# A change to a kernel

A Trainium2 kernel in raw Bass. Each change is traced through the code before it is run; then its result is given, and at the end why.

## The inputs

From the reference program:

~~~python
D_MODEL = 1024
BATCH = 1
SEQ = 256
DEPTH = 2
N_MIXERS = 2
CONV_WIDTH = 3
HEAD_DIM = 64
N_Q_HEADS = D_MODEL // HEAD_DIM
N_KV_HEADS = 4
GROUP = N_Q_HEADS // N_KV_HEADS
WINDOW = 128
BLOCK = 128
D_FF = ((8 * D_MODEL // 3 + 255) // 256) * 256
QKV_WIDTH = (N_Q_HEADS + 2 * N_KV_HEADS) * HEAD_DIM
N_CONV_LAYERS = (DEPTH + 1) // 2
N_ATTN_LAYERS = DEPTH // 2
EPS = 1e-6
A_Q_HEADS = 8
A_KV_HEADS = 2
A_BLOCK = 128
ROPE_THETA = 10000.0
B_HEADS = 8
GRID_W = 64
NA_MAX_KH = 8
NA_KW = 16
NA_QBLOCK_W = 16
NA_SPAN_W = 2 * NA_KW
A_Q_DIM = A_Q_HEADS * HEAD_DIM
A_KV_DIM = A_KV_HEADS * HEAD_DIM
B_DIM = B_HEADS * HEAD_DIM
ATTN_IN = A_Q_DIM + 2 * A_KV_DIM + 3 * B_DIM
ATTN_OUT = A_Q_DIM + B_DIM
SSM_D_INNER = 2 * D_MODEL
SSM_HEAD_DIM = 64
SSM_HEADS = SSM_D_INNER // SSM_HEAD_DIM
SSM_GROUPS = 8
SSM_STATE = 128
SSM_CONV = 5
SSM_CHUNK = 128
SSM_CONV_DIM = SSM_D_INNER + 2 * SSM_GROUPS * SSM_STATE
SSM_IN = SSM_D_INNER + SSM_CONV_DIM + 2 * SSM_HEADS
LN_EPS = 1e-5
def setup_inputs(seed=0):
    out = dict(first_inputs(seed))
    for name, value in second_inputs(seed + 1).items():
        if name != "x":
            out[name + "_2"] = value
    return out
def setup_inputs(seed=0):
    import zlib
    import numpy as np
    out = dict(_drawn_inputs(seed))
    spreads = {}
    factors = {'attn_q_gain': 4.981,
     'attn_k_gain': 4.91,
     'attn_sinks': 24.669,
     'attn_sink_2': 56.764,
     'attn_rpb_2': 6.652,
     'ssm_conv_b_2': 5.511,
     'ssm_D_2': 6.99,
     'ssm_norm_w_2': 3.208}
    for name, (base, spread) in spreads.items():
        noise = np.random.default_rng([zlib.crc32(name.encode()), seed]).standard_normal(out[name].shape)
        drawn = base * np.exp(spread * noise) if base else spread * noise
        out[name] = __import__('jax').numpy.asarray(drawn.astype(out[name].dtype))
    for name, factor in factors.items():
        out[name] = (out[name] * factor).astype(out[name].dtype)
    return out
~~~

## The kernel

This version passes the check below. Parts that the changes do not touch are left out, as marked.

~~~python
import math
from contextlib import ExitStack
import numpy as np
import concourse.bass as bass
from concourse import mybir
F32 = mybir.dt.float32
F32R = mybir.dt.float32r
ALU = mybir.AluOpType
ACT = mybir.ActivationFunctionType
AX = mybir.AxisListType.X
P = 128
T = 256
MT = T // P
D = 1024
KT = D // P
SLOTS = 3
CHUNK = 2048
WIDE = CHUNK // KT
# ... lines 19 to 38 left out
    def up(self, *key):
        self.n += 1
        assert self.at.setdefault(key, self.n) == self.n, key
        return self.sem, 1
# ... lines 43 to 54 left out
def build(nc, A):
    ctx = ExitStack()
    with ctx:
# ... lines 58 to 74 left out
        act, act_at = place("act", [P, 2, KT, T], F32R)
        acthi, actlo = act[:, 0, :, :], act[:, 1, :, :]
        mixhi, mixhi_at = place("mixhi", [P, 2 * KT, T], F32R)
        mixlo, mixlo_at = place("mixlo", [P, 2 * KT, T], F32R)
# ... lines 79 to 87 left out
        ps = ctx.enter_context(nc.psum_tensor("ps", [P, 8, 512], F32))
# ... lines 89 to 96 left out
        q_t = (place("q_hi", [P, 8, T], F32R, offset=shared + 18432)[0], mixlo[:, 0:KT, :])
# ... lines 98 to 139 left out
        def w8(t):
            return t[:, :].rearrange("p (k n) -> p k n", k=KT)
        def w4(t):
            return t[:, :].rearrange("p (k n) -> p k n", k=KT // 2)
# ... lines 144 to 147 left out
        PIECES = {"conv": 2, "ffn0": 2, "swa": 2, "ffn1": 2, "na": 2, "mlp0": 2, "ssm": 4, "mlp1": 2}
        RMS, LN = ("conv", "ffn0", "swa"), ("na", "mlp0", "ssm", "mlp1")
        stats = {}
        for name, pieces in PIECES.items():
            if name in RMS:
                stats[name] = scratch(MT * (pieces + 1))
            elif name in LN:
                stats[name] = scratch(MT * pieces * 6)
        stats["in"] = scratch(5)
        IN_PARTS = (slice(0, 2), slice(2, 5))
        NORM_OF = ["in", "conv", "ffn0", "swa", "ffn1", "na", "mlp0", "ssm", "mlp1"]
# ... lines 159 to 175 left out
        multiplied, part, turned = signal("multiplied"), signal("part_multiplied"), signal("acts_turned")
# ... lines 177 to 189 left out
        added, stat, summed, scaled = (signal(n) for n in ("added", "stat", "summed", "scaled"))
# ... lines 191 to 224 left out
        def ssm_out(half, n):
            return SSM + 25 + 4 * half + n
# ... lines 227 to 240 left out
                            sink=ROW["sinks2"] + 4 * g, bias=lambda w: window_)
            return dict(m=m, nk=2, g=g, q=2 * g, k=lambda u: 2 + 2 * (g - 2) + u // 2,
                        v=lambda u: 1792 + (4 * (g - 2) + u) * HD, out=2 * g, sink=None, bias=lambda w: rpb_tile(m, g - 2)[:, w, :])
        GROUP = {"swa": swa_group, "na": na_group}
        N_GROUPS = 8
        QKV_COLS = {"swa": (D, 0, 256, 512, 768, D + 256), "na": tuple(range(0, QKV2, WIDE))}
        QKV_BANKS = {"swa": tuple((SWA + n) % SLOTS for n in range(5)) + (6,),
                     "na": tuple((NA + n) % SLOTS for n in range(7)) + (6, 7)}
        SCORES_AFTER = {"swa": (3, 4), "na": (5, 6)}
        def score_bank(n):
            return 2 * (n % 2) if n < 6 else 2
        def part_of(ap, m, d):
            return ap[:, 64 * m + 32 * d:64 * m + 32 * d + 32]
        def head_cols(ap, m, d, g):
            return part_of(ap, m, d)[:, 4 * g:4 * g + 4]
        def group_cols(ring, g, m):
            return spread(ring[:, g // 2 % 2, m, 4 * HD * (g % 2):], [HD, 4], [1, HD])
        dt, a, edge = (ssm_small[:, n, :] for n in range(3))
        dt_v = h[:, 0, 512:640]
        dt_t = h[:, 0, 768:768 + T]
        ln_dt, capped_dt, less_dt = (h[:, 1, n * P:(n + 1) * P] for n in range(3))
        CONV_STEP = {0: 0, 1: 1, 3: 2, 4: 3}
        ITEM_STEP = {1: 0, 2: 1, 4: 2, 5: 3}
        def turn_place(half, k):
            if half == 0:
                return (TOP, 1, 2)[k % 3], 0
            return ((2, 0), (2, T), (TOP, 0), (TOP, T), (4, 0), (5, 0), (6, 0), (7, 0))[k]
        def turned_with(half, k):
# ... lines 269 to 275 stand in the diff
        def conv_tile(G, j):
            return (4 * G, 4 * G + 2, 16 + 2 * G, 24 + 2 * G)[j]
        def conv_dest(G, j):
            return (xs_t[:, G % 2, 0:2, :], xs_t[:, G % 2, 2:4, :], bc_t[:, 0:2, :], bc_t[:, 2:4, :])[j]
        def item(n):
            return n // MT, n % MT
        def sp_program(e):
            e.dma_start(x[:, 0, :], A["x"][0, 0:P, :]).then_inc(const_landed[X_IN[0]], 16)
            def load(c, halves):
                if c == 1:
                    e.wait_ge(raw_landed[0], 32)
                if c >= SLOTS:
                    e.wait_ge(*split(c - SLOTS))
                for dst, src in halves:
                    e.dma_start(dst, src).then_inc(raw_landed[c % SLOTS], 16)
            def columns(c, w, first):
                a_, b_ = w8(raw[c % SLOTS]), w.rearrange("(k p) n -> p k n", p=P)[:, :, first:first + WIDE]
                load(c, [(a_[:, 0:4, :], b_[:, 0:4, :]), (a_[:, 4:8, :], b_[:, 4:8, :])])
            def half_rows(c, w, n):
                a_ = w4(raw[c % SLOTS])
                b_ = w.rearrange("(k p) n -> p k n", p=P)[:, 4 * (n % 2):4 * (n % 2) + 4, 512 * (n // 2):512 * (n // 2) + 512]
                load(c, [(a_[:, 2 * k:2 * k + 2, :], b_[:, 2 * k:2 * k + 2, :]) for k in range(2)])
            def down(c, w, t):
                a_ = w2(raw[c % SLOTS])
                load(c, [(a_[:, k, :], w[t * 2 * P + k * P:t * 2 * P + (k + 1) * P, :]) for k in range(2)])
            def gate_up(c, w, t, q):
                a_ = raw[c % SLOTS][:, :].rearrange("p (k g n) -> p g k n", k=KT, g=2)
                b_ = w.rearrange("(k p) n -> p k n", p=P)
# ... lines 304 to 348 left out
            for half in range(2):
                for n in range(4):
                    columns(ssm_out(half, n), w_out[KT * P * half:KT * P * (half + 1), :], n * WIDE)
            mlp(MLP1, 1)
            for m in range(MT):
                for j in range(2):
                    e.wait_ge(*scaled(8, m, j))
# ... lines 356 to 359 left out
        def pe_program(e):
# ... lines 361 to 367 left out
            def feature_products(s, ks=range(KT), fs=range(2)):
                hi, lo = w8(whi[s]), w8(wlo[s])
                for f in fs:
                    out, cols = ps[:, s, f * T:(f + 1) * T], slice(f * P, (f + 1) * P)
                    for k in ks:
                        e.matmul(out, hi[:, k, cols], acthi[:, k, :], start=k == 0 and f == fs[0], stop=False, skip_group_check=True)
                        e.matmul(out, hi[:, k, cols], actlo[:, k, :], start=False, stop=False, skip_group_check=True)
                        last = e.matmul(out, lo[:, k, cols], acthi[:, k, :], start=False, stop=k == KT - 1, skip_group_check=True)
                return last
            def wide_high(s, b, ks=range(KT), m=0, opens=True, fs=(0, 1)):
                hi, tile = w8(whi[s]), slice(m * P, (m + 1) * P)
                for f in fs:
                    out = ps[:, b + f, :].rearrange("p (a n) -> p a n", a=2)[:, :, tile]
                    for k in ks:
                        last = e.matmul(out, hi[:, k, f * P:(f + 1) * P], act[:, :, k, tile], start=k == 0 and opens, stop=False,
                                        skip_group_check=True)
                return last
            def wide_low(s, b, fs=(0, 1)):
                lo = w8(wlo[s])
                for f in fs:
                    for k in range(KT):
                        last = e.matmul(ps[:, b + f, 0:T], lo[:, k, f * P:(f + 1) * P], act[:, 0, k, :], start=False,
                                        stop=k == KT - 1, skip_group_check=True)
                return last
            def wide_rounded(s, b):
                hi = w8(whi[s])
                for f in range(2):
                    for k in range(KT):
                        e.matmul(bank2(b + f), hi[:, k, f * P:(f + 1) * P], act[:, :, k, :], start=k == 0, stop=False,
                                 skip_group_check=True)
            def token_products(s, xhi, xlo, place_of, m, ks=range(KT), opens=True, passes=(0, 1, 2)):
                hi, lo = w8(whi[s]), w8(wlo[s])
                out = place_of(m)
                for k in ks:
                    xh, xl = (v[:, k, m * P:(m + 1) * P] for v in (xhi, xlo))
                    for n, (x_, w_) in enumerate(((xh, hi), (xh, lo), (xl, hi))):
                        if n in passes:
                            last = e.matmul(out, x_, w_[:, k, :], start=opens and k == n == 0, stop=k == KT - 1 and n == passes[-1],
# ... lines 406 to 417 left out
            def feature_chunk(c):
# ... lines 419 to 421 left out
                feature_products(s).then_inc(*multiplied.up(c))
            def wide_chunk(c, i):
# ... lines 424 to 429 left out
                wide_low(s, b).then_inc(*multiplied.up(c))
                free[b] = free[b + 1] = joined(c)
            def first_chunk():
# ... lines 433 to 441 left out
                wide_low(CONV, 0).then_inc(*multiplied.up(CONV))
                free[0] = free[1] = joined(CONV)
            def token_chunk(c, bank=None, between=()):
# ... lines 445 to 451 left out
                token_products(s, acthi, actlo, bank_of(b), 1, opens=False).then_inc(*multiplied.up(c))
            def turn_input():
                keep_warm(24)
                for m in range(MT):
                    for b in range(4):
                        if b % 2 == 0:
                            e.wait_ge(*scaled(0, m, b // 2))
# ... lines 459 to 463 left out
            def turn_tile(n, m, js=(0, 1)):
                src = h if n in (1, 2, 3) else x
                for j in js:
                    if n == 4:
                        e.wait_ge(*added("ffn1", m, j))
                    else:
                        e.wait_ge(*scaled(n, m, j))
# ... lines 471 to 473 left out
            def first_wide_chunks(n, c):
# ... lines 475 to 489 left out
                for i in range(3):
                    s, b = (c + i) % SLOTS, banks[i]
                    for j in range(2):
                        if i == 0:
                            e.wait_ge(*act_lo(n, 1, j))
                        wide_high(s, b, range(4 * j, 4 * j + 4), m=1, opens=False)
                    e.wait_ge(*split(c + i))
                    wide_low(s, b).then_inc(*multiplied.up(c + i))
                    if i < 2:
                        free[b] = free[b + 1] = joined(c + i)
            def first_token_chunks(n, c):
# ... lines 501 to 514 left out
                for j in range(2):
                    e.wait_ge(*act_lo(n, 1, j))
                    last = token_products(s, acthi, actlo, bank_of(s), 1, range(4 * j, 4 * j + 4), opens=False)
                last.then_inc(*multiplied.up(c))
                token_products(s2, acthi, actlo, bank_of(s2), 1, passes=(0, 2), opens=False)
                e.wait_ge(*split(c + 1))
                for m in range(MT):
                    last = token_products(s2, acthi, actlo, bank_of(s2), m, passes=(1,), opens=False)
                last.then_inc(*multiplied.up(c + 1))
            def project(st, c0, n_norm, piece_ready, begun=False):
                take(0)
                if not begun:
# ... lines 527 to 532 left out
                    last.then_inc(*multiplied.up(c0))
# ... lines 534 to 537 left out
                row_products((c0 + 1) % SLOTS, 1, 0, 0).then_inc(*part.up(st, 0, 0))
# ... lines 539 to 542 left out
                last.then_inc(*part.up(st, 0, 1))
# ... lines 544 to 546 left out
                last.then_inc(*multiplied.up(c0 + 1))
                take(3)
                row_products((c0 + 2) % SLOTS, 0, 3, 1).then_inc(*multiplied.up(c0 + 2))
# ... lines 550 to 553 left out
                last.then_inc(*multiplied.up(c0 + 3))
# ... lines 555 to 564 left out
            def last_downs(st, c, t, hidden, n_norm):
                turn_at = {2: {(1, 1, 1): 0, (2, 0, 0): 1}, 4: {(0, 1, 1): 0, (1, 0, 1): 1}, 6: {(2, 0, 0): 0, (2, 0, 1): 1}, 8: {}}[n_norm]
                for i in range(3):
                    e.wait_ge(*split(c + i))
                    e.wait_ge(*hidden[i])
                    for n in range(2):
                        last = down_tile((c + i) % SLOTS, (t + i) % 3, 0, n)
                        if i == 2:
                            last.then_inc(*part.up(st, 0, n))
                    if i == 0:
                        down_tile(c % SLOTS, t % 3, 1, 0)
                for i in range(3):
                    for n in range(i == 0, 2):
                        for k in range(2):
                            last = down_tile((c + i) % SLOTS, (t + i) % 3, 1, n, (k,))
                            if n == k == 1:
                                last.then_inc(*multiplied.up(c + i))
                            elif i == 2 and k == 1:
                                last.then_inc(*part.up(st, 1, 0))
# ... lines 584 to 597 left out
            def ffn(st, c0, norm):
                last = D_FF // 256 - 1
                first_wide_chunks(norm, c0)
                for t in range(1, last + 1):
# ... lines 602 to 604 left out
                    if d is not None and t < last:
# ... lines 606 to 608 left out
                        down_products(c % SLOTS, d % 3, joined(c0 + 2) if d == 0 else None).then_inc(*multiplied.up(c))
                last_downs(st, c0 + 30, last - 2, [hid_lo(st, last - 2 + i, 1) for i in range(3)], norm + 1)
            def mlp(st, c0, norm):
                last = D_FF2 // 256 - 1
                first_wide_chunks(norm, c0)
                for t in range(2, last + 1):
# ... lines 615 to 621 left out
                    down_products(c % SLOTS, d % 3, joined(c0 + 2) if d == 0 else None).then_inc(*multiplied.up(c))
# ... lines 623 to 658 left out
            def attend(st, c0, first, beside):
# ... lines 660 to 696 left out
                project_group(1, 1).then_inc(*multiplied.up(c0))
# ... lines 698 to 749 left out
            def ssm():
# ... lines 751 to 760 left out
                token_products(sz, acthi, actlo, bank_of(sz), 0, passes=(1,), opens=False)
                turn_tile(6, 1)
                for j in range(2):
                    e.wait_ge(*act_lo(6, 1, j))
                    last = token_products(sz, acthi, actlo, bank_of(sz), 1, range(4 * j, 4 * j + 4), opens=False)
                last.then_inc(*multiplied.up(SSM))
                free[sz] = z_gated(0)
                wide_high(s, s - 1, m=1, opens=False, fs=(1,))
                e.wait_ge(*split(SSM_DT))
                wide_low(s, s - 1, (1,)).then_inc(*multiplied.up(SSM_DT))
# ... lines 771 to 827 left out
                    for d in range(2):
                        last = e.matmul(out[d], exp_rows(g // 2, 2 * m + d), exp_col[g % 2][:, 2 * m + d, :, :], start=False, stop=True,
                                        skip_group_check=True)
                    last.then_inc(*cum_summed.up(n))
                def outputs(n):
                    (g, m), par = item(n), n % 2
                    bank = 6 + par
                    e.wait_ge(*xdec_made(n))
                    e.wait_ge(*gram_copied(g))
                    if n == 1:
                        e.wait_ge(*parts_kept())
                    if n >= 2:
                        e.wait_ge(*summed_y(n - 2))
                    e.matmul(ps[:, bank, 4 * HD:8 * HD], gram_all[:, g % 2, (2 - m) * P:(3 - m) * P],
                             xdec[:, par, :, :].rearrange("p u n -> p (u n)"), start=True, stop=True).then_inc(*crossed.up(n))
                    e.wait_ge(*made(n))
                    for u in range(4):
                        last = e.matmul(ps[:, bank, u * HD:(u + 1) * HD], weight[:, par, u, :],
                                        xs[:, g // 2 % 2, m, (4 * (g % 2) + u) * HD:(4 * (g % 2) + u + 1) * HD],
                                        start=True, stop=True)
                    last.then_inc(*inner.up(n))
                def turn_y(half, k):
                    b, c = turn_place(half, k)
                    for m in range(MT):
                        last = e.transpose(ps[:, b, c + m * P:c + (m + 1) * P], y[:, m, (KT * half + k) * P:(KT * half + k + 1) * P], ident)
                    last.then_inc(*y_turned.up(half, k))
                def out_products(half, n, m, ks=range(KT)):
# ... lines 855 to 861 stand in the diff
                            last = e.matmul(out_place(n, m), p_, w_[:, k, :], start=opens and k == q == 0,
                                            stop=half == 1 and k == KT - 1 and q == 2, skip_group_check=True)
                    return last
                for G in range(4):
                    for k in range(6):
                        c = ssm_step(G, k) if (G, k) != (0, 2) else None
                        n = 4 * (G - 1) + ITEM_STEP[k] if G and k in ITEM_STEP else None
                        if n is not None:
                            decays(n)
                        if k == 3 and G:
                            make_gram(2 * G - 1)
                        if k in CONV_STEP:
                            feature_chunk(c)
                            free[c % SLOTS] = windowed(G, CONV_STEP[k], 1)
                        elif c is not None:
                            token_chunk(c)
                            free[c % SLOTS] = z_gated(2 * G + k // 3)
                        if k == 0 and G:
                            make_gram(2 * G - 2)
                        if n is not None:
                            outputs(n)
                        if G == 0 and k == 0:
                            turn_dt()
                        if G == 0 and k == 4:
                            make_edge()
                        if G == 0 and k == 5:
                            turn_parts()
# ... lines 889 to 897 left out
                e.wait_ge(*split(ssm_out(0, 0)))
                for k in range(KT):
                    e.wait_ge(*y_lo(0, k))
                    out_products(0, 0, 0, (k,))
                    if k + 3 < KT:
                        turn_y(0, k + 3)
                make_gram(6)
                out_products(0, 0, 1).then_inc(*multiplied.up(ssm_out(0, 0)))
                outputs(12)
                make_gram(7)
                decays(13)
                e.wait_ge(*split(ssm_out(0, 1)))
                out_products(0, 1, 0)
                e.wait_ge(*y_scaled(2))
                e.wait_ge(*gram_copied(7))
                for k in range(4):
                    turn_y(1, k)
                out_products(0, 1, 1).then_inc(*multiplied.up(ssm_out(0, 1)))
                outputs(13)
                for n in (2, 3):
                    decays(12 + n)
                    if n == 2:
                        e.wait_ge(*y_lo(1, 3))
                    e.wait_ge(*split(ssm_out(0, n)))
                    out_products(0, n, 0)
                    out_products(0, n, 1).then_inc(*multiplied.up(ssm_out(0, n)))
                    outputs(12 + n)
                for n in range(2):
                    e.wait_ge(*split(ssm_out(1, n)))
                    for m in range(MT):
                        out_products(1, n, m, range(4))
                e.wait_ge(*y_scaled(3))
                for k in range(4, KT):
                    turn_y(1, k)
                for k in range(4, KT):
# ... lines 933 to 950 stand in the diff
            keep_warm(24)
            e.wait_ge(const_landed[IDENT_IN], 16)
            turn_input()
            first_chunk()
            for n in range(1, 12):
                wide_chunk(CONV + n, n)
            project("conv", CONV + 12, 1, lambda p: mix_lo(p))
            ffn("ffn0", FFN0, 1)
            swa()
            ffn("ffn1", FFN1, 3)
            na()
            mlp("mlp0", MLP0, 5)
            ssm()
            mlp("mlp1", MLP1, 7)
        def act_program(e):
            def hi(c):
                if c >= N_CHUNKS:
                    return
                s = c % SLOTS
                e.wait_ge(raw_landed[s], 32 * (c // SLOTS + 1))
                if c >= SLOTS:
                    e.wait_ge(*multiplied(c - SLOTS))
                e.activation(whi[s][:, :], raw[s][:, :], ACT.Copy).then_inc(*rounded.up(c))
            def square(st, m, piece):
                if st not in RMS:
                    return
                n = D // PIECES[st]
                cols, at_ = slice(piece * n, (piece + 1) * n), m * (PIECES[st] + 1) + piece
                e.wait_ge(*added(st, m, piece))
                e.activation(h[:, m, cols], x[:, m, cols], ACT.Square, scale=1.0 / math.sqrt(D),
                             accum_out=stats[st][:, at_:at_ + 1]).then_inc(*squared.up(st, m, piece))
# ... lines 982 to 993 left out
            def next_stage(n, st, c, projected=False):
                for piece in range(2):
                    square(st, 0, piece)
                if st != "ssm":
                    hi(c)
                if projected:
# ... lines 1000 to 1005 left out
                if not projected:
# ... lines 1007 to 1011 left out
            def load_rows(n, *vs):
                if n in (2, 6, 8):
                    e.wait_ge(*scaled(n - 1, 1, 1))
                for k, v in enumerate(vs):
                    e.dma_start(lnrow[:, k, :], v.rearrange("(a d) -> a d", a=1).to_broadcast([P, D])).then_inc(rows_landed[n], 16)
            def copy_low(c, i, before):
                e.wait_ge(*multiplied(c))
# ... lines 1019 to 1033 left out
            def project(st, c0, norm):
# ... lines 1035 to 1037 left out
                next_stage(norm, st, c0 + 4, projected=True)
# ... lines 1039 to 1108 left out
            def swa(c0):
                exps, turn, mix = attend("swa")
                def copy(n):
                    first = QKV_COLS["swa"][n]
                    e.wait_ge(*multiplied(c0 + n))
# ... lines 1114 to 1150 left out
            def na(c0):
                exps, turn, mix = attend("na")
                def copy(n):
                    first = QKV_COLS["na"][n]
                    e.wait_ge(*multiplied(c0 + n))
# ... lines 1156 to 1188 left out
            def ssm():
                def z_gate(n):
                    c = ssm_step(n // 2, 2 + 3 * (n % 2))
                    e.wait_ge(*multiplied(c))
# ... lines 1193 to 1199 left out
                e.wait_ge(*multiplied(SSM_DT))
                e.activation(dt_t, ps[:, SSM_DT % SLOTS, T:2 * T], ACT.Copy).then_inc(*low_copied.up(SSM_DT))
                def window_chunk(i, G, j):
                    q, c, first_tile = i % 2, ssm_step(G, (0, 1, 3, 4)[j]), conv_tile(G, j)
                    e.wait_ge(*multiplied(c))
# ... lines 1205 to 1244 left out
                def make_cols(part):
                    if part == 0:
                        e.wait_ge(*parts_kept())
                    for u in range(4):
                        last = e.activation(exp_col[part][:, :, u, :], parts_t, ACT.Identity, scale=column("sum_head", 4 * part + u), bias=column("less_head", 4 * part + u))
                    last.then_inc(*cols_made.up(part))
# ... lines 1251 to 1280 left out
                def turn_y(half, k):
                    b, c = turn_place(half, k)
                    e.wait_ge(*y_turned(half, turned_with(half, k)))
                    e.activation((acthi, mixhi)[half][:, k, :], ps[:, b, c:c + T], ACT.Copy,
                                 scale=column("ssm_norm", KT * half + k)).then_inc(*y_hi.up(half, k))
# ... lines 1286 to 1355 left out
                for k in range(KT):
# ... lines 1357 to 1362 left out
                hi(ssm_out(0, 0) + 2)
# ... lines 1364 to 1369 left out
                hi(ssm_out(0, 1) + 2)
                for n in (2, 3):
# ... lines 1372 to 1374 left out
                    hi(ssm_out(0, n) + 2)
                    square_y(11 + n)
                hi(ssm_out(1, 0) + 2)
# ... lines 1378 to 1380 left out
                for k in range(4, KT):
                    turn_y(1, k)
                for n in (1, 2):
                    hi(ssm_out(1, n) + 2)
                next_stage(7, "ssm", MLP1)
# ... lines 1386 to 1409 left out
            ssm()
            load_rows(8, A["ln2_g_2"][1], A["ln2_b_2"][1])
            mlp("mlp1", MLP1)
        def dve_program(e):
# ... lines 1414 to 1419 left out
            def add(st, src, m, piece):
                n = D // PIECES[st]
                v, at_ = x[:, m, piece * n:(piece + 1) * n], m * PIECES[st] + piece
                if st in LN:
                    e.scalar_tensor_tensor(out=v, in0=v, scalar=ALPHA, in1=src, op0=ALU.mult, op1=ALU.add).then_inc(*added.up(st, m, piece))
                    e.wait_ge(*added(st, m, piece))
                    e.bn_stats(stats[st][:, 6 * at_:6 * at_ + 6], v).then_inc(*stat.up(st, m, piece))
                else:
                    e.tensor_tensor(v, src, v, ALU.add).then_inc(*added.up(st, m, piece))
            def input_norm():
                def mean(m):
# ... lines 1431 to 1435 left out
                    e.tensor_reduce(mean_square[0][:, m:m + 1], stats["in"][:, IN_PARTS[m]], AX, ALU.add).then_inc(*summed.up(0, m))
                e.wait_ge(const_landed[X_IN[1]], 16)
                half = x[:, 1, 512:D]
                e.tensor_tensor_reduce(out=h[:, 1, 512:D], in0=half, in1=half, scale=1.0 / D, scalar=0.0, op0=ALU.mult, op1=ALU.add,
# ... lines 1440 to 1442 left out
                for m in range(MT):
                    e.wait_ge(*rms_made(0, m))
                    for j in range(2):
                        cols = slice(512 * j, 512 * j + 512)
                        e.tensor_scalar(h[:, m, cols], x[:, m, cols], rms[0][:, m:m + 1], None, ALU.mult).then_inc(*scaled.up(0, m, j))
# ... lines 1448 to 1455 left out
            def scale(n, m):
                st = NORM_OF[n]
                r = rms[n][:, m:m + 1]
                if n < 4:
# ... lines 1460 to 1462 left out
                    e.tensor_reduce(mean_square[n][:, m:m + 1], stats[st][:, m * width:(m + 1) * width], AX,
                                    ALU.add).then_inc(*summed.up(n, m))
# ... lines 1465 to 1467 left out
                    for j in range(2):
                        cols = slice(512 * j, 512 * j + 512)
                        e.scalar_tensor_tensor(out=h[:, m, cols], in0=x[:, m, cols], scalar=r, in1=lnrow[:, 0, cols],
                                               op0=ALU.mult, op1=ALU.mult).then_inc(*scaled.up(n, m, j))
                else:
                    width = 6 * PIECES[st]
                    e.wait_ge(*stat(st, m, PIECES[st] - 1))
                    e.bn_aggr(mean_var[n][:, 2 * m:2 * m + 2], stats[st][:, m * width:(m + 1) * width]).then_inc(*averaged.up(n, m))
                    e.wait_ge(*averaged(n, m))
                    e.tensor_scalar(mean[n][:, m:m + 1], mean_var[n][:, 2 * m + 1:2 * m + 2], LN_EPS, None, ALU.add).then_inc(*summed.up(n, m))
                    e.wait_ge(*summed(n, m))
                    if m == 0:
                        e.wait_ge(rows_landed[n], 32)
                    halves = [x[:, m, 512 * j:512 * j + 512] for j in range(2)]
                    for j, v in enumerate(halves):
                        e.scalar_tensor_tensor(out=v, in0=v, scalar=mean_var[n][:, 2 * m:2 * m + 1],
                                               in1=lnrow[:, 0, 512 * j:512 * j + 512], op0=ALU.subtract,
                                               op1=ALU.mult).then_inc(*centred.up(n, m, j))
                    e.wait_ge(*rms_made(n, m))
                    for j, v in enumerate(halves):
                        e.wait_ge(*centred(n, m, j))
                        e.scalar_tensor_tensor(out=v, in0=v, scalar=r, in1=lnrow[:, 1, 512 * j:512 * j + 512],
                                               op0=ALU.mult, op1=ALU.add).then_inc(*scaled.up(n, m, j))
            def make_acts(n, m, js=(0, 1)):
                for j in js:
                    e.wait_ge(*act_hi(n, m, j))
                    e.tensor_tensor(actlo[:, 4 * j:4 * j + 4, m * P:(m + 1) * P], turn_bank(m, j).rearrange("p (k n) -> p k n", k=4),
                                    f32(acthi[:, 4 * j:4 * j + 4, m * P:(m + 1) * P]), ALU.subtract).then_inc(*act_lo.up(n, m, j))
            def next_stage(n, c, sum_tile, projected=False):
                sum_tile(0)
                if n != 4:
                    scale(n, 0)
                if n == 8:
# ... lines 1501 to 1514 stand in the diff
                lo(c + 1)
            def conv(c0):
                for j in range(4):
                    c = c0 + 3 * j
                    lo(c + 2)
                    join(c, 3 * j)
                    lo(c + 3)
                    if j == 0:
                        e.wait_ge(*cleared())
                    join(c + 1, 3 * j + 1)
                    e.wait_ge(*joined(c + 1))
                    e.tensor_tensor(u_sb[:, :, 2:T + 2], sum_sb[:, (j + 1) % 2, :, :], sum_sb[:, j % 2, :, :], ALU.mult).then_inc(*u_made.up(j))
                    for n in range(3):
                        for f in range(2):
                            w = column("conv_w", (2 - n) * KT + 2 * j + f)
                            src = u_sb[:, f, 2 - n:2 - n + T]
                            if n == 0:
                                if f == 0:
                                    e.wait_ge(*u_made(j))
                                e.tensor_scalar(y_sb[:, f, :], src, w, None, ALU.mult).then_inc(*tap.up(j, n, f))
                            else:
                                e.wait_ge(*tap(j, n - 1, f))
                                e.scalar_tensor_tensor(out=y_sb[:, f, :], in0=src, scalar=w, in1=y_sb[:, f, :],
                                                       op0=ALU.mult, op1=ALU.add).then_inc(*tap.up(j, n, f))
                    lo(c + 4)
                    join(c + 2, 3 * j + 2)
                    e.wait_ge(*joined(c + 2))
# ... lines 1542 to 1545 left out
            def join(c, i):
                b = up_bank(c, i)
                e.wait_ge(*low_copied(c))
                e.tensor_tensor(sum_sb[:, i % 2, :, :], ps[:, b:b + 2, 0:T], low_sb[:, i % 2, :, :], ALU.add).then_inc(*joined.up(c))
            def project(st, c0, norm):
# ... lines 1551 to 1553 left out
                def sum_tile(m, pieces=(0, 1)):
                    for n in pieces:
                        if m == 0:
                            e.wait_ge(*part(st, 0, n))
                        else:
                            e.wait_ge(*multiplied(c0 + 1 + 2 * n))
                        add(st, ps[:, 2 * n + m, :], m, n)
                next_stage(norm, c0 + 4, sum_tile, projected=True)
            def down_sums(st, c):
                def sum_tile(m, pieces=(0, 1)):
                    for n in pieces:
                        if m == n == 1:
                            e.wait_ge(*multiplied(c))
                        else:
                            e.wait_ge(*part(st, m, n))
                        add(st, ps[:, ACC + 2 * m + n, :], m, n)
                return sum_tile
# ... lines 1571 to 1617 left out
            def attend(st):
                def weigh(n):
# ... lines 1620 to 1633 left out
                    for w in range(4):
                        last = e.tensor_tensor_reduce(out=p4[:, w, :], in0=s4[:, w, :], in1=g["bias"](w), scale=SCALE, scalar=-3e38,
                                                      op0=ALU.add, op1=ALU.max, accum_out=neg[:, w:w + 1])
# ... lines 1637 to 1640 left out
                    else:
# ... lines 1642 to 1648 left out
                        e.tensor_tensor(sunk4, sink, neg4, ALU.add).then_inc(*topped.up(st, n, 1))
                def normalise(n):
# ... lines 1651 to 1655 left out
                    if g["sink"] is not None:
                        e.tensor_tensor(den, den, es, ALU.add).then_inc(*weigh_step.up(st, n, "den"))
# ... lines 1658 to 1668 left out
            def head_sum(n):
                e.wait_ge(*head_squared(n))
                e.tensor_reduce(spread(head_total[n], [4, MT], [1, 4]), spread(head_squares[:, 0, :], [4 * HD, MT], [HD, 4], [1, HD]),
                                AX, ALU.add).then_inc(*head_summed.up(n))
# ... lines 1673 to 1720 left out
            def near_bias(m):
# ... lines 1722 to 1724 left out
                for g in (1, 0):
# ... lines 1726 to 1728 left out
                    e.scalar_tensor_tensor(out=rpb_tile(m, g).rearrange("p u (a n) -> p u a n", a=4), in0=mirrored, scalar=1 / SCALE,
                                           in1=near, op0=ALU.mult, op1=ALU.add).then_inc(*near_biased.up(m, g))
            def rope():
                half = HD // 2
                e.wait_ge(*copied("na", 2))
                for m in range(MT):
# ... lines 1735 to 1746 left out
                    e.tensor_tensor(spread(probs[:, m, 3, :], [2 * HD, 2], [HD, 2], [1, HD]),
                                    spread(v[:, 512:], [HD, 2], [0, 2], [1, HD]),
                                    spread(rot[:, 512:], [HD, 2], [0, 2], [1, HD]), ALU.add)
                    e.tensor_tensor(v[:, 0:512], v[:, 0:512], rot[:, 0:512], ALU.add).then_inc(*roped.up(m))
# ... lines 1751 to 1782 left out
            def ssm():
# ... lines 1784 to 1786 left out
                e.tensor_tensor(dt_t, ps[:, SSM_DT % SLOTS, 0:T], dt_t, ALU.add).then_inc(*joined.up(SSM_DT))
# ... lines 1788 to 1792 left out
                def bias_dt():
                    e.wait_ge(*dt_turned())
                    e.wait_ge(const_landed[ROWS_IN], 16)
                    e.tensor_tensor(two(dt_v), spread(ps[:, SSM_DT % SLOTS, T + 64:], [P, 2], [1, 64]),
                                    over_m(rows[:, ROW["dt_bias"]:]), ALU.add).then_inc(*dt_step.up("biased"))
                    e.wait_ge(*dt_step("biased"))
                    e.scalar_tensor_tensor(out=e_, in0=dt_v, scalar=-1.0, in1=dt_v, op0=ALU.mult, op1=ALU.min).then_inc(*dt_step.up("minus_abs"))
                def log_ratio():
                    e.wait_ge(*dt_act("exp"))
                    e.tensor_scalar(u_, e_, 1.0, None, ALU.add).then_inc(*dt_step.up("one_plus"))
# ... lines 1803 to 1806 left out
                    e.scalar_tensor_tensor(out=u_, in0=u_, scalar=-1.0, in1=same, op0=ALU.add, op1=ALU.add).then_inc(*dt_step.up("less"))
                    e.wait_ge(*dt_step("less"))
                    e.reciprocal(u_, u_).then_inc(*dt_step.up("inverse"))
                def make_dt():
# ... lines 1811 to 1813 left out
                    e.tensor_tensor(u_, u_, same, ALU.add).then_inc(*dt_step.up("mended"))
# ... lines 1815 to 1817 left out
                    e.scalar_tensor_tensor(out=dt, in0=dt_v, scalar=0.0, in1=u_, op0=ALU.max, op1=ALU.add).then_inc(*dt_step.up("dt"))
# ... lines 1819 to 1823 left out
                def conv_taps(G, k, ts=(0, 1, 3, 4)):
                    j = CONV_STEP[k]
                    i, q, first_tile = 4 * G + j, j % 2, conv_tile(G, j)
                    for t in ts:
# ... lines 1828 to 1831 left out
                        for f in range(2):
                            w = column("ssm_conv_w", t * 32 + first_tile + f)
                            last = e.scalar_tensor_tensor(out=taps[:, q, f, :], in0=window[:, q, f, t:t + T], scalar=w,
                                                          in1=taps[:, q, f, :], op0=ALU.mult, op1=ALU.add)
# ... lines 1836 to 1840 left out
                def make_parts():
                    def part(t):
                        return spread(exp_parts[:, 0, 0, t, :], [32, 16], [1, 8])
                    sums, less = (v.rearrange("p (a n) -> p a n", n=8) for v in (ps[:, TOP, P:2 * P], less_dt))
                    e.tensor_copy(part(0), sums)
# ... lines 1846 to 1848 left out
                    e.tensor_tensor(part(1), sums, f32(part(0)), ALU.subtract)
                    e.tensor_copy(part(2), less).then_inc(*parts_step.up("rounded"))
                    e.wait_ge(*parts_step("rounded"))
                    e.tensor_tensor(part(3), less, f32(part(2)), ALU.subtract).then_inc(*parts_step.up("split"))
                def make_rows(p):
                    if p == 0:
                        e.wait_ge(*parts_kept())
                    for dst, src in ((exp_row[p], parts_t),) if p < 3 else ((exp_row_last[0], parts_t[:, 0:2, :]),
                                                                            (exp_row_last[1], parts_t[:, 2:4, :])):
                        last = e.tensor_scalar(dst[:, :, :], src, column("less_of_pair", p), column("sum_of_pair", p), ALU.mult, ALU.add)
                    last.then_inc(*rows_made.up(p))
                def decays(n):
# ... lines 1861 to 1865 left out
                    e.tensor_tensor(out, decay[:, par, 0, :], decay[:, par, 1, :], ALU.add).then_inc(*decays_added.up(n))
# ... lines 1867 to 1870 left out
                def outputs(n):
# ... lines 1872 to 1881 left out
                    e.tensor_tensor(carried[:, par, :, :], carried[:, par, :, :], skipped[:, par, :, :], ALU.add).then_inc(*carry.up(n, 1))
                    e.wait_ge(*carry(n, 1))
                    e.tensor_tensor(carried[:, par, :, :], half(0), carried[:, par, :, :], ALU.add).then_inc(*summed_y.up(n))
                def turn_y(half, k):
# ... lines 1886 to 1888 left out
                    e.scalar_tensor_tensor(out=lo_part[:, k, :], in0=ps[:, b, c:c + T], scalar=column("ssm_norm", KT * half + k),
# ... lines 1890 to 1927 left out
                    lo(ssm_step(G, 4) + 2)
                    if G == 0:
                        make_rows(0)
                    conv_taps(G, 4, (0, 1))
                    if G:
                        decays(n0 + 3)
                    conv_taps(G, 4, (3, 4))
                    if G:
                        outputs(n0 + 2)
                        make_rows(G)
                outputs(11)
                for k in range(KT):
                    turn_y(0, k)
                lo(ssm_step(3, 5) + 2)
                decays(12)
                lo(ssm_out(0, 0) + 2)
                outputs(12)
                decays(13)
                for k in range(4):
                    turn_y(1, k)
                lo(ssm_out(0, 1) + 2)
                outputs(13)
                for n in (2, 3):
                    decays(12 + n)
                    lo(ssm_out(0, n) + 2)
                    outputs(12 + n)
                for k in range(4, KT):
# ... lines 1955 to 1970 stand in the diff
            lo(1)
            conv(CONV)
            project("conv", CONV + 12, 1)
            ffn("ffn0", FFN0)
            swa(SWA)
            ffn("ffn1", FFN1)
            na(NA)
            mlp("mlp0", MLP0)
            ssm()
            mlp("mlp1", MLP1)
        def pool_program(e):
            def rsqrt(key, total, n, count, eps, mean_, out):
                e.tensor_scalar(mean_, total, 1.0 / n, eps, ALU.mult, ALU.add).then_inc(*mean_made.up(*key))
                e.wait_ge(*mean_made(*key))
                e.tensor_tensor(out, mean_, minus_half[:, 0:count], ALU.pow).then_inc(*rms_made.up(*key))
            def rms_norm(n):
                for m in range(MT):
                    e.wait_ge(*summed(n, m))
                    e.tensor_tensor(rms[n][:, m:m + 1], mean_square[n][:, m:m + 1], minus_half[:, 0:1], ALU.pow).then_inc(*rms_made.up(n, m))
            def lo(c):
                s = c % SLOTS
                e.wait_ge(*rounded(c))
                e.tensor_tensor(wlo[s][:, :], raw[s][:, :], f32(whi[s][:, :]), ALU.subtract).then_inc(*split_by_pool.up(c))
            def layer_norm(n):
                for m in range(MT):
# ... lines 1996 to 2001 stand in the diff
                    (g, m), par = item(n), n % 2
                    src, c = (0, 32) if m == 1 else (1, 96)
                    if n == 0:
                        e.wait_ge(*edge_scaled())
                    e.wait_ge(*xs_copied(g // 2, 1))
                    if n >= 2:
                        e.wait_ge(*crossed(n - 2))
                    e.tensor_tensor(xdec[:, par, :, :], group_cols(xs, g, src), spread(edge[:, c + 4 * g:], [1, 4], [0, HD]),
                                    ALU.mult).then_inc(*xdec_made.up(n))
                    if n >= 2:
                        e.wait_ge(*summed_y(n - 2))
                    e.tensor_tensor(skipped[:, par, :, :], group_cols(xs, g, m), spread(rows[:, ROW["skip"] + 4 * g:], [1, 4], [0, HD]),
                                    ALU.mult).then_inc(*skip_made.up(n))
                def gate_y(n):
                    (g, m), par = item(n), n % 2
                    e.wait_ge(*summed_y(n))
                    e.wait_ge(*z_gated(g))
                    e.tensor_tensor(spread(y[:, m, 4 * HD * g:], [HD, 4], [1, HD]), carried[:, par, :, :], group_cols(z, g, m),
                                    ALU.mult).then_inc(*y_gated.up(n))
                def norm_pair(G):
                    e.wait_ge(*y_squared(4 * G + 3))
                    rsqrt(("pair", G), totals[:, 4 * G:4 * G + 4], 4 * HD, 4, 1e-5, pair_mean[G], pair_rms[G])
                    e.wait_ge(*rms_made("pair", G))
                    for m in range(MT):
                        v = spread(y[:, m, 8 * HD * G:], [4 * HD, 2], [1, 4 * HD])
                        last = e.tensor_tensor(v, v, spread(pair_rms[G][:, m:], [2, 2], [0, 4 * HD]), ALU.mult)
                    last.then_inc(*y_scaled.up(G))
# ... lines 2029 to 2076 left out
            e.wait_ge(*scaled(2, 1, 1))
# ... lines 2078 to 2085 left out
            e.wait_ge(*scaled(3, 1, 1))
            rpb = A["rpb"]
            (sh, _), (sr, _), _ = rpb.ap
            for n in (1, 2, 3, 0):
                m, g = divmod(n, 2)
                if n == 0:
                    e.wait_ge(*multiplied(FFN1 + 32))
# ... lines 2093 to 2099 left out
            ssm()
# ... lines 2101 to 2131 left out
PAR, PAR_N = spans([("norm_mixer0", KT), ("conv_w", 3 * KT), ("q_gain", 1), ("k_gain", 1), ("ssm_conv_w", SSM_TAPS * 32),
# ... lines 2133 to 2155 left out
    half = HD // 2
# ... lines 2157 to 2162 left out
def head_columns():
    part, head = np.arange(P) // 8 % 4, np.arange(P) % 8
    of_head = head[:, None] == np.arange(8)[None, :]
    of_pair = np.arange(P)[:, None] // 32 == np.arange(4)[None, :]
    is_sum, is_less = part[:, None] < 2, part[:, None] >= 2
# ... lines 2168 to 2194 left out
~~~

## The check

Each version is built for the chip and then run in the instruction-level simulator with its race detector on. The run must end, and the outputs must be finite and agree with the reference within bounds. A version can fail by a data race, a semaphore race, a deadlock, NaN or inf, wrong values, a read of memory that it has not written, or a refusal by the build. The simulator fills memory that was never written with NaN and refuses most reads of bytes that still belong to an earlier tile.

## Change 1, to the kernel above

~~~diff
--- before.py
+++ after.py
@@ -269,7 +269,7 @@
             return k | 1 if half == 1 and k < 4 else k
         def out_place(n, m):
             if n < 2:
-                return ps[:, n, m * T:(m + 1) * T]
+                return ps[:, m, n * T:(n + 1) * T]
             return ps[:, (2, 3)[m], (n - 2) * T:(n - 1) * T]
         def turn_bank(m, j):
             return ps[:, ACC + 2 * m + j, :]
@@ -855,7 +855,7 @@
                     c = ssm_out(half, n)
                     hi, lo = (w8(w[c % SLOTS]) for w in (whi, wlo))
                     hi_part, lo_part = ((acthi, actlo), (mixhi, mixlo))[half]
-                    opens = half == 0 and (m == 0 if n < 2 else n == 2)
+                    opens = half == 0 and n % 2 == 0
                     for k in ks:
                         xh, xl = (v[:, k, m * P:(m + 1) * P] for v in (hi_part, lo_part))
                         for q, (p_, w_) in enumerate(((xh, hi), (xh, lo), (xl, hi))):
@@ -933,18 +933,18 @@
                     e.wait_ge(*y_lo(1, k))
                     out_products(1, 0, 0, (k,))
                 out_products(1, 0, 1, range(4, KT)).then_inc(*multiplied.up(ssm_out(1, 0)))
-                for m in range(MT):
-                    last = out_products(1, 1, m, range(4, KT))
-                last.then_inc(*multiplied.up(ssm_out(1, 1)))
+                out_products(1, 1, 0, range(4, KT)).then_inc(*part.up("ssm", 0, 1))
                 for n in (2, 3):
                     e.wait_ge(*split(ssm_out(1, n)))
                     last = out_products(1, n, 0)
                 last.then_inc(*part.up("ssm", 0, 3))
+                out_products(1, 1, 1, range(4, KT)).then_inc(*multiplied.up(ssm_out(1, 1)))
                 out_products(1, 2, 1).then_inc(*multiplied.up(ssm_out(1, 2)))
-                out_products(1, 3, 1, range(4))
+                out_products(1, 3, 1, range(2))
                 turn_tile(7, 0, (0,))
-                out_products(1, 3, 1, range(4, 8)).then_inc(*multiplied.up(ssm_out(1, 3)))
+                out_products(1, 3, 1, range(2, 4))
                 turn_tile(7, 0, (1,))
+                out_products(1, 3, 1, range(4, KT)).then_inc(*multiplied.up(ssm_out(1, 3)))
                 free[0] = free[1] = added("ssm", 1, 1)
                 free[2], free[3] = added("ssm", 0, 3), added("ssm", 1, 3)
             e.wait_ge(*zeroed())
@@ -1501,14 +1501,16 @@
                     sum_tile(1)
                     scale(n, 1)
                     return
-                if projected or n == 7:
+                if projected:
                     sum_tile(1, (0,))
+                if n == 7:
+                    sum_tile(1, (0, 1))
                 if n not in POOL_SPLITS:
                     lo(c)
                 if n == 6:
                     sum_tile(1, (0,))
                 make_acts(n, 0)
-                sum_tile(1, (1,) if projected or n in (6, 7) else (0, 1))
+                sum_tile(1, (2, 3) if n == 7 else (1,) if projected or n == 6 else (0, 1))
                 if n != 4:
                     scale(n, 1)
                 make_acts(n, 1)
@@ -1955,16 +1957,13 @@
                     turn_y(1, k)
                 lo(ssm_out(1, 0) + 2)
                 lo(ssm_out(1, 1) + 2)
-                for n in range(2):
-                    e.wait_ge(*multiplied(ssm_out(1, n)))
-                    for m in range(MT):
-                        add("ssm", out_place(n, m), m, n)
-                def sum_tile(m, pieces=(0, 1)):
-                    for n in (2 + piece for piece in pieces):
-                        if m == 0:
-                            e.wait_ge(*part("ssm", 0, 3))
-                        else:
-                            e.wait_ge(*multiplied(ssm_out(1, 3)))
+                def sum_tile(m, pieces=(0, 1, 2, 3)):
+                    for n in pieces:
+                        if n % 2 == 0:
+                            if m == 0:
+                                e.wait_ge(*part("ssm", 0, n + 1))
+                            else:
+                                e.wait_ge(*multiplied(ssm_out(1, n + 1)))
                         add("ssm", out_place(n, m), m, n)
                 next_stage(7, MLP1, sum_tile)
             input_norm()
@@ -1996,6 +1995,7 @@
                     e.wait_ge(*summed(n, m))
                     e.tensor_tensor(rms[n][:, m:m + 1], mean[n][:, m:m + 1], minus_half[:, 0:1], ALU.pow).then_inc(*rms_made.up(n, m))
                     if m == 0 and n in POOL_SPLITS:
+                        e.wait_ge(*scaled(n, 0, 1))
                         lo(POOL_SPLITS[n])
             def ssm():
                 def prepare(n):
~~~

### Trace

1. The hunks in order:
- `out_place` for n < 2 moves from bank n, columns m*T, to bank m, columns n*T.
- `opens` becomes `half == 0 and n % 2 == 0`.
- The PE tail gets a new `part` key ("ssm", 0, 1). `multiplied(ssm_out(1, 1))` moves after `part("ssm", 0, 3)`. The last product is split 2/2/4 around two transposes.
- DVE `next_stage` for n == 7 now sums tile 1 as (0, 1), then (2, 3).
- DVE `ssm` loses its up-front adds, and `sum_tile` covers four pieces.
- Pool `layer_norm` waits `scaled(n, 0, 1)` before its `lo`.

2. Layout. T = 256 and a bank holds 512 fp32. Bank 0 holds (n=0, m=0) at 0:256 and (n=1, m=0) at 256:512. Bank 1 holds the same for m=1. Banks 2 and 3 keep n=2, 3. The four places per tile do not overlap, and each stays within one bank.

3. Does `opens` clear a live partial sum? The Trainium skill's PSUM page says a start clears the bits of the whole bank in the written quadrants, and later matmuls overwrite where the bit is clear.
- (0,0,0) starts bank 0 at k=0, q=0 only; the loop calls with k=1..7 do not start.
- (0,0,1) starts bank 1.
- (0,1,0) and (0,1,1) have n=1, so no start. Their columns 256:512 have clear bits, are overwritten at k=0, q=0, then accumulate.
- n=2 starts bank 2 for m=0 and bank 3 for m=1, as before; n=3 does not.
- Half 1 never starts.

Each bank gets one start, ahead of all its other products.

4. Bank 1 is now written earlier, at `out_products(0, 0, 1)` instead of `out_products(0, 1, 0)`. Who still holds it? `turn_place(0, k)` returns `(TOP, 1, 2)[k % 3], 0`, so k = 1, 4, 7 transpose into bank 1. The preceding loop runs `e.wait_ge(*y_lo(0, k))` for k = 0..7; trip k=4 issues `turn_y(0, 7)`, and trip k=7 waits `y_lo(0, 7)`. That DVE result is the low part of the same tile ACT rounded into `acthi`. The wait inside DVE's `turn_y` for `y_hi` is left out, but the k=7 product reads both parts, so the passing program had to order it. Half 1's transposes use banks 2, TOP, 4 to 7, not 1.

5. `make_gram(6)` precedes the new bank 1 write, and its bank is left out. `e.wait_ge(*gram_copied(7))` stands just before transposes into banks 2 and TOP, which fits a gram in one of those. `outputs` writes banks 6 and 7. No printed line puts a gram or a decay in bank 1.

6. PE tail by hand:
- (1,0,1) over k=4..7 raises `multiplied(ssm_out(1,0))`.
- (1,1,0) over k=4..7 raises `part("ssm",0,1)`. Bank 0 is finished.
- (1,2,0), (1,3,0) fill bank 2 and raise `part("ssm",0,3)`.
- (1,1,1) over k=4..7 finishes bank 1 and raises `multiplied(ssm_out(1,1))`.
- (1,2,1), then (1,3,1) in ranges 0:2, 2:4, 4:8, fill bank 3.

Every k of n=0 and n=1 is covered: k=0..3 came from the earlier `range(4)` loop, which also waited the splits. For (1,3,1), 2+2+4 = 8. `multiplied` still rises in chunk order (1,0) to (1,3). Only PE raises `part`, and the new key is unique; the TensorE page says matmuls complete in program order.

7. Do DVE reads collide with PE writes?
- m=0, n=0 waits `part(0,1)`: DVE reads bank 0 while PE is on banks 2, 1, 3.
- n=2 waits `part(0,3)`: DVE reads bank 2 while PE is on bank 1, then 3.
- m=1, pieces (0,1): n=0 waits `multiplied(ssm_out(1,1))`; DVE reads bank 1 while PE is on bank 3 or transposing to banks `ACC`, `ACC + 1`.
- m=1, pieces (2,3): n=2 waits `multiplied(ssm_out(1,3))`, after the final write to bank 3.

Odd n has no wait of its own, yet the even n before it already waited for the later odd chunk. No bank conflict remains here.

8. Could the tail deadlock? PE's `turn_tile(7, 0, (0,))` waits `scaled(7,0,0)`; the other half waits `scaled(7,0,1)`. DVE reaches both through `sum_tile(0)` and `scale(7, 0)`, which need `part(0,1)`, `part(0,3)`, `rows_landed[7]` and Pool's `rms_made(7,0)`; all precede. DVE's two `lo` calls before that take ssm_out(1,2) and (1,3). The latter's `hi` waits `multiplied(ssm_out(1,0))`, already raised. `sum_tile(1, (0,1))` needs a signal issued before the transposes. `make_acts(7, 0)` needs the transposes, which do not wait on it. `multiplied(ssm_out(1,3))` now follows both transposes, and neither needs it.

9. ACT slots: `hi(ssm_out(1, 2) + 2)` is MLP1 and waits `multiplied(ssm_out(1,1))`. That increment now requires the splits of (1,2) and (1,3), whose `hi` calls come earlier on ACT: (1,3) is the n=1 trip. All reads of (1,1)'s weights precede the increment, so overwriting `whi` and `wlo` of that slot is ordered.

10. Statistics: DVE adds now run (0,0)..(0,3), (1,0)..(1,3). `scale(7, m)` waits `stat(st, m, 3)`, the last for that m. Piece width is 1024/4 = 256, matching `out_place`. No tile's x is added twice: n=7 takes (0,1) then (2,3). `free[0] = free[1] = added("ssm", 1, 1)` comes after `added("ssm", 0, 1)`, so bank 0 is covered too; banks 2 and 3 have their own.

11. Transposes for tile 0 lead ACT and DVE to write `acthi` and `actlo` while half 1 products run. Those read `mixhi`, `mixlo` by `hi_part, lo_part`. The readers of act, half 0, were issued before and complete before.

12. Pool's wait: `scaled(n, 0, 1)` needs `rms_made(n,0)`, raised two lines above on Pool. DVE's `scale(n, 0)` precedes its first use of `rms_made(n,1)` and of anything from the Pool split. No cycle; it merely delays `lo`.

13. Weighing: the riskiest new access is the early start in bank 1 at `out_products(0, 0, 1)`, closed by `e.wait_ge(*y_lo(0, k))` at k=7. The remaining doubt is the unprinted gram bank and the unprinted ACT `next_stage`. The forecast is that the version passes.

Verdict before the run: it passes the check (chance of passing: 88 in 100).

### Result

The version passed the check. It also gave the right result on a Trainium2 chip.

## Why change 1 passed

A near version failed with a data race:

~~~text
PsumBankConflict: PSUM bank conflict (core 0): DVE READ(ps) and the earlier PE WRITE(ps) both use PSUM bank 1, partitions 0-31, and nothing orders them: the earlier instruction is PE instruction #6707 and engine DVE is only synchronized with PE instructions through #6656.
Prior Instruction I-12369 :  PE Matmult out=[dt.float32@ps_set+768:[[4096, 128], [1, 256]]] in=[dt.float32r@whi2_54_set+1024:[[2048, 128], [1, 256]], dt.float32r@mixlo_62_set+1152:[[4096, 128], [1, 128]]] start_tensor_calc=False stop_tensor_calc=False tile_size=(128, 128) tile_position=(0, 0) 
[cut]
~~~

From that version to this one (the hunks that bear on the fault; 2 others are left out):

~~~diff
--- before.py
+++ after.py
@@ -270,5 +270,5 @@
         def out_place(n, m):
             if n < 2:
-                return ps[:, n, m * T:(m + 1) * T]
+                return ps[:, m, n * T:(n + 1) * T]
             return ps[:, (2, 3)[m], (n - 2) * T:(n - 1) * T]
         def turn_bank(m, j):
@@ -937,5 +937,6 @@
                 for n in (2, 3):
                     e.wait_ge(*split(ssm_out(1, n)))
-                    out_products(1, n, 0).then_inc(*part.up("ssm", 0, n))
+                    last = out_products(1, n, 0)
+                last.then_inc(*part.up("ssm", 0, 3))
                 out_products(1, 1, 1, range(4, KT)).then_inc(*multiplied.up(ssm_out(1, 1)))
                 out_products(1, 2, 1).then_inc(*multiplied.up(ssm_out(1, 2)))
@@ -1957,13 +1958,11 @@
                 lo(ssm_out(1, 0) + 2)
                 lo(ssm_out(1, 1) + 2)
-                e.wait_ge(*multiplied(ssm_out(1, 0)))
-                for m in range(MT):
-                    add("ssm", out_place(0, m), m, 0)
-                def sum_tile(m, pieces=(1, 2, 3)):
+                def sum_tile(m, pieces=(0, 1, 2, 3)):
                     for n in pieces:
-                        if m == 0:
-                            e.wait_ge(*part("ssm", 0, n))
-                        else:
-                            e.wait_ge(*multiplied(ssm_out(1, n)))
+                        if n % 2 == 0:
+                            if m == 0:
+                                e.wait_ge(*part("ssm", 0, n + 1))
+                            else:
+                                e.wait_ge(*multiplied(ssm_out(1, n + 1)))
                         add("ssm", out_place(n, m), m, n)
                 next_stage(7, MLP1, sum_tile)
~~~

The easiest place to break was DVE reading one token tile's sums while PE still fills the other. `return ps[:, m, n * T:(n + 1) * T]` gives each tile its own bank for n < 2. The two pieces now sharing a bank are both finished before either is read: `e.wait_ge(*part("ssm", 0, n + 1))`, or `e.wait_ge(*multiplied(ssm_out(1, n + 1)))` for m = 1.

The near version used bank n, columns m * T. The message's write at ps+768 is bank 1, columns 256 to 511. With `mixlo` +1152 (k = 4, m = 1), it is the third matmul of `out_products(1, 1, 1, range(4, KT))`. DVE was synchronized only through #6656. From there, 48 matmuls of n = 2, 3 for m = 0 plus three more give #6707, so #6656 is likely the last matmul of (1,1,0), raising `part("ssm", 0, 1)`. The DVE read is likely `out_place(1, 0)`, in bank 1 but disjoint columns.

The deciding rule is the message's, and the Trainium skill's PSUM page agrees: two engines may not use one bank and quadrant at once, whatever the columns. In this version PE is on banks 2, 1, 3 while bank 0 is read. The near version also read n = 2 after `part("ssm", 0, 2)` with n = 3 still filling bank 2; this version waits for `part("ssm", 0, 3)`.

The trace in hindsight. Step 7 decided it: it pairs DVE's reads of the sums with PE's current bank or last write, and it finds that odd n is covered because "the even n before it already waited for the later odd chunk". Step 4 rests on the left-out `y_hi` wait, step 5 guesses the gram bank from `gram_copied(7)`, and step 7 uses `ACC`, whose value is not printed. The simulator and chip passes show no fault from the gram bank or the unprinted ACT `next_stage` in this run, though they do not show which bank the gram uses. Step 13 names the early start in bank 1 as riskiest, though the near version broke at the DVE read that step 7 closes.

To carry over. When partial results are drained from PSUM earlier, list for each read every region sharing its bank and check that the wait covers the last PE write to any of them, not just to the columns read.
